# A change to a kernel

A Trainium2 kernel in Tile. Each change is traced through the code before it is run; then its result is given, and at the end why.

## The inputs

From the reference program:

~~~python
D_MODEL = 1024
BATCH = 1
SEQ = 1024
DEPTH = 1
N_META = 16
CHUNK = 128
Q_BLOCK = 128
PAD = CHUNK - N_META
D_SSD = 2 * D_MODEL
SSD_HEAD_DIM = 64
H_SSD = D_SSD // SSD_HEAD_DIM
SSD_GROUPS = 4
D_STATE = 128
CONV_K = 4
CONV_DIM = D_SSD + 2 * SSD_GROUPS * D_STATE
H_ATT = 16
ATT_HEAD_DIM = 64
D_ATT = H_ATT * ATT_HEAD_DIM
N_COLS = D_SSD + CONV_DIM + H_SSD + D_ATT + 3 * D_ATT + H_ATT + 2 * D_MODEL
EPS = 1e-6
PLE_DIM = 256
HEAD_DIM = 64
DIFF_HEADS = 4
DIFF_QK = 2 * HEAD_DIM
DIFF_V = 2 * HEAD_DIM
DIFF_WIDTH = DIFF_HEADS * DIFF_V
DIL_HEADS = 8
DIL_WIDTH = DIL_HEADS * HEAD_DIM
DIL_PATTERNS = ((128, 1), (512, 4), (2048, 16))
MIX_WIDTH = DIFF_WIDTH + DIL_WIDTH
NORM_EPS = 1e-6
MASK_VALUE = -1e30
IN_SPLIT_SIZES = (
    DIFF_HEADS * DIFF_QK,
    DIFF_HEADS * DIFF_QK,
    DIFF_WIDTH,
    DIL_WIDTH,
    DIL_WIDTH,
    DIL_WIDTH,
    MIX_WIDTH,
)
IN_WIDTH = sum(IN_SPLIT_SIZES)
_drawn_inputs = setup_inputs
def setup_inputs(seed=0):
    out = dict(first_inputs(seed))
    for name, value in second_inputs(seed + 1).items():
        if name != "x":
            out[name + "_2"] = value
    return out
def setup_inputs(seed=0):
    import zlib
    import numpy as np
    out = dict(_drawn_inputs(seed))
    spreads = {}
    factors = {'mix_norm_g_2': 6.635,
     'diff_q_norm_g_2': 8.0,
     'diff_k_norm_g_2': 8.0,
     'lambda_q1_2': 6.07,
     'lambda_k1_2': 4.399,
     'lambda_k2_2': 3.909,
     'diff_sub_norm_g_2': 8.0,
     'dil_q_norm_g_2': 8.0,
     'dil_k_norm_g_2': 8.0,
     'ple_norm_g_2': 8.0}
    for name, (base, spread) in spreads.items():
        noise = np.random.default_rng([zlib.crc32(name.encode()), seed]).standard_normal(out[name].shape)
        drawn = base * np.exp(spread * noise) if base else spread * noise
        out[name] = __import__('jax').numpy.asarray(drawn.astype(out[name].dtype))
    for name, factor in factors.items():
        out[name] = (out[name] * factor).astype(out[name].dtype)
    return out
~~~

## The kernel

This version passes the check below. Parts that the changes do not touch are left out, as marked.

~~~python
from contextlib import ExitStack
import numpy as np
import concourse.bass as bass
import concourse.tile as tile
from concourse import mybir
from concourse._compat import with_exitstack
F32 = mybir.dt.float32
F32R = mybir.dt.float32r
BF16 = mybir.dt.bfloat16
I32 = mybir.dt.int32
AF = mybir.ActivationFunctionType
ALU = mybir.AluOpType
AX = mybir.AxisListType
T = 1024
META = 16
L = T + META
# ... lines 17 to 31 left out
def _param_layout():
    off = 0
    for name, n in (("norm_pre", 8), ("mix", 8), ("ple", 8), ("conv_w", 96), ("conv_b", 24),
                    ("d_skip", 16), ("ssd_norm", 16), ("gate_bias", 16), ("dqg", 1), ("dkg", 1),
                    ("bqg", 1), ("bkg", 1), ("sub", 1), ("b48", 1), ("sgn", 1)):
        PARAM_COLS[name] = (off, off + n)
        off += n
    return off
# ... lines 40 to 43 left out
NROW = 1312
NTAB = 2112
ORDERS = ("qqqqNNvNvNzNvezzvzx",
          "qqttqfffqNtNtvNvNvNvfztezzxz",
          "fqfqqqtNftNtfvNvtvtNveNzzzzx")
RATIOS = (0.68452, 0.27895)
# ... lines 50 to 56 stand in the diff
        self.ctx, self.psx = ctx, None
        self.psum(8, 0)
        self.n = 0
        self.halfs = None
    def slot(self, name, dt=F32, w=SLOT):
        self.n += 1
        return self.big.tile([128, w], dt, tag="big", name=f"{name}_{self.n}")
    def half(self, name):
        if self.halfs is None:
            return self.slot(name, w=512)
        return self.halfs.tile([128, 512], F32, tag="half", name=name, bufs=11)
    def psum(self, one, two):
        if self.psx:
            self.psx.close()
        self.psx = self.ctx.enter_context(ExitStack())
        self.ps = self.psx.enter_context(self.tc.tile_pool(name="ps", bufs=1, space=bass.MemoryType.PSUM))
        self.one, self.two = one, two
    def bank(self):
        b = self.ps.tile([128, 512], F32, tag="bank", name="bank", bufs=self.one)
        return b
    def bank2(self):
        return self.ps.tile([128, 2, 512], F32, tag="bank2", name="bank2", bufs=self.two)
# ... lines 79 to 81 left out
    def mm3(self, ps, lh, ll, rh, rl, start, stop):
        te = self.nc.tensor
        te.matmul(ps, lh, rh, start=start, stop=False)
        te.matmul(ps, lh, rl, start=False, stop=False)
        te.matmul(ps, ll, rh, start=False, stop=stop)
    def split_sb(self, src, hi, lo, pool=False, vector=False):
        if pool:
            self.nc.gpsimd.tensor_copy(out=hi, in_=src)
        else:
            self.nc.scalar.activation(out=hi, in_=src, func=AF.Copy)
        (self.nc.vector if vector else self.nc.gpsimd).tensor_tensor(out=lo, in0=src, in1=hi.bitcast(F32), op=ALU.subtract)
    def split_ps(self, src, hi, lo, scale=1.0):
        nc = self.nc
        nc.scalar.activation(out=hi, in_=src, func=AF.Copy, scale=scale)
        if scale == 1.0:
            nc.vector.tensor_tensor(out=lo, in0=src, in1=hi.bitcast(F32), op=ALU.subtract)
        else:
            nc.vector.scalar_tensor_tensor(out=lo, in0=src, scalar=scale, in1=hi.bitcast(F32),
# ... lines 100 to 112 left out
    def _wsplit(self, i, vector=False):
        if i < len(self.wq) and i not in self.wsp:
            self._wload(i)
            raw = self.wraw.pop(i)
# ... lines 117 to 121 left out
    def strip(self, key):
# ... lines 123 to 129 left out
        hi, lo = self.wsp.pop(i)
        c = self.wq[i][1].shape[2]
        return (hi.rearrange("p (k c) -> p k c", c=c), lo.rearrange("p (k c) -> p k c", c=c))
    def project(self, key, act, pieces, consume, m=128, fine=False):
        wh, wl = self.strip(key)
        nk = wh.shape[1]
        for n, (c0, c1) in enumerate(pieces):
            ps = self.bank()
# ... lines 138 to 145 left out
    def const_loads(self):
        nc, t = self.nc, self.t
        self.cm = self.cst.tile([128, 4, 128], F32, name="cm")
        nc.sync.dma_start(out=self.cm, in_=t["cm"])
        self.ident, self.U, self.Ls = (self.cm[:, i, :] for i in range(3))
# ... lines 151 to 177 left out
    def rsqrt(self, v, pool):
# ... lines 179 to 184 left out
        E = self.nc.gpsimd if pool else V
# ... lines 186 to 196 left out
        ps = self.bank()
# ... lines 198 to 204 left out
        ps = self.bank()
# ... lines 206 to 210 left out
        ps = self.bank()
# ... lines 212 to 246 left out
        for g, c0 in (((0, 1, 2), 0), ((3, 4, 5), 272), ((6, 7, 8), 656)):
# ... lines 248 to 275 left out
    def dt_f(self):
# ... lines 277 to 282 left out
        ps = self.bank()
# ... lines 284 to 295 left out
        ps = self.bank()
        te = nc.tensor
# ... lines 298 to 321 left out
        self.d_csp = self.dr.tile([16, L], F32, name="d_csp")
# ... lines 323 to 325 left out
    def dt_ssd(self):
        nc, te, V, cst, sp = self.nc, self.nc.tensor, self.nc.vector, self.cst, self.sp
# ... lines 328 to 333 left out
        ps = self.bank()
        te.matmul(ps[:, 0:256], self.U, adt[:, 1:9, :])
        te.matmul(ps[:, 256:512], self.Ls, adt[:, 1:9, :])
# ... lines 337 to 340 left out
        ps = self.bank()
        te.matmul(ps[:16, 0:32], self.Ls[:16, :16], adt[:16, 0, :])
# ... lines 343 to 346 left out
        for g in range(2):
            ps = self.bank()
            for c in range(4):
                te.transpose(ps[:32, c * 128:(c + 1) * 128], self.acs[:, 4 * g + c, :], self.ident)
            nc.scalar.activation(out=arow[:32, g * 512:(g + 1) * 512], in_=ps[:32, :], func=AF.Copy)
# ... lines 352 to 357 left out
    def split_heads(self, src, hl, c0, c1, scale, perm=False):
        nc = self.nc
        hi, lo = (x[:, c0:c1] for x in hl)
        if perm:
            src, hi, lo = by_class(src), classes(hi), classes(lo)
        nc.scalar.activation(out=hi, in_=src, func=AF.Copy, scale=scale)
        nc.vector.scalar_tensor_tensor(out=lo, in0=src, scalar=scale, in1=hi.bitcast(F32), op0=ALU.mult,
                                       op1=ALU.subtract)
    def score_pair(self, S, q, k, start=True, stop=True):
        for n, (a, b) in enumerate(((0, 0), (0, 1), (1, 0))):
            for j in range(2):
                r = slice(64 * j, 64 * j + 64)
                self.nc.tensor.matmul(S[j], q[a][r], k[b][r], start=start and n == 0, stop=stop and n == 2)
    def v_tokens(self, vT, blocks):
# ... lines 372 to 374 left out
        for g in range(0, len(blocks), 4):
            ps = self.bank()
            for n, c0 in enumerate(blocks[g:g + 4]):
                nc.tensor.transpose(ps[:, n * 128:(n + 1) * 128], vT[:, c0:c0 + 128], self.ident)
            nc.scalar.activation(out=v[:, g * 128:g * 128 + 512], in_=ps, func=AF.Copy)
        return vv
    def v_meta(self, vT):
# ... lines 382 to 385 left out
        for j in range(2):
            a = slice(64 * j, 64 * j + 64)
# ... lines 388 to 390 left out
        vm = self.slot("vm", w=512)
        ps = self.bank()
        for t in range(4):
            nc.tensor.transpose(ps[:, t * 128:(t + 1) * 128], z[:, t], self.ident)
        nc.scalar.activation(out=vm, in_=ps, func=AF.Copy)
        return vm.rearrange("p (t c) -> p t c", c=128)
    def fox_project(self, p, st):
# ... lines 398 to 405 left out
        yield from self.project(("v", p), self.u1, PIECES_L,
                                lambda ps, c0, c1: nc.scalar.activation(out=vT[:, c0:c1], in_=ps, func=AF.Copy))
        st["vT"] = vT
    def fox_gate(self, p, st):
        zs = self.slot("zs", w=T)
        st["zs"] = zs
        yield from self.project(("za", p), self.u1, PIECES_T,
                                lambda ps, c0, c1: self.silu2(ps, zs[:, c0 - 16:c1 - 16]))
    def silu2(self, ps, out):
        nc = self.nc
        nc.scalar.activation(out=out, in_=ps, func=AF.Tanh, scale=0.5)
        nc.vector.scalar_tensor_tensor(out=out, in0=out, scalar=1.0, in1=ps, op0=ALU.add, op1=ALU.mult)
    @staticmethod
    def pipeline(n, A, B, C, pre=lambda i: None):
        yield A(0)
        yield A(1)
        for i in range(n):
            pre(i)
            if i + 2 < n:
                yield A(i + 2)
            if i + 2 == n:
                yield None
            if i:
                yield C(i - 1)
            yield B(i)
# ... lines 431 to 452 stand in the diff
            W = 16 + 128 * (i + 1)
            n = -(-W // 512)
# ... lines 455 to 507 stand in the diff
            ps = self.bank()
# ... lines 509 to 515 stand in the diff
            self.nc.scalar.activation(out=out, in_=ps, func=AF.Copy)
        else:
            self.nc.vector.tensor_copy(out=out, in_=ps)
    def conv_strip(self, j):
        nc, V = self.nc, self.nc.vector
        raw = self.slot("raw")
        nc.vector.memset(raw[:, 0:3], 0.0)
        yield from self.project(("xbc", j), self.u1, PIECES_L,
                                lambda ps, c0, c1: nc.scalar.activation(out=raw[:, 3 + c0:3 + c1], in_=ps, func=AF.Copy))
        acc = self.slot("acc")
        w = lambda k: self.cwh[:, k * 24 + j:k * 24 + j + 1]
        nc.scalar.activation(out=acc[:, :L], in_=raw[:, 3:3 + L], func=AF.Identity, scale=w(3),
                             bias=self.cwh[:, 96 + j:97 + j])
        for k in (0, 1, 2):
            V.scalar_tensor_tensor(out=acc[:, :L], in0=raw[:, k:k + L], scalar=w(k), in1=acc[:, :L], op0=ALU.mult,
                                   op1=ALU.add)
        nc.scalar.activation(out=raw[:, :L], in_=acc[:, :L], func=AF.Tanh)
        V.scalar_tensor_tensor(out=acc[:, :L], in0=raw[:, :L], scalar=1.0, in1=acc[:, :L], op0=ALU.add, op1=ALU.mult)
        return acc
    def ssd_project(self, g, st):
# ... lines 536 to 538 left out
        for q in range(4):
            a = yield from self.conv_strip(4 * g + q)
            st["x"].append(a)
    def ssd_chunks(self, g, st):
        nc, te, V, G = self.nc, self.nc.tensor, self.nc.vector, self.nc.gpsimd
        hs = slice(8 * g, 8 * g + 8)
        y = [self.slot("yq", w=T) for _ in range(4)]
# ... lines 546 to 549 left out
        def tokens(c, c0, w):
            ps = self.bank()
            for q in range(4):
                te.transpose(ps[:w, q * 128:(q + 1) * 128], st["x"][q][:, c0:c0 + w], self.ident)
            xdt = self.ph.tile([128, 512], F32, tag="xdt", name="xdt", bufs=2)
            V.tensor_tensor(out=hview(xdt[:w]), in0=hview(ps[:w]),
                            in1=self.sp[:w, c, hs].unsqueeze(2).to_broadcast([w, 8, 64]), op=ALU.mult)
            if c == 8:
                return xdt, None, None
            pb = self.bank()
            te.transpose(pb[:w, :128], st["B"][:, c0:c0 + w], self.ident)
            bt = self.ph.tile([128, 2, 128], F32R, tag="bt", name="bt", bufs=2)
            nc.scalar.activation(out=bt[:w, 0], in_=pb[:w, :128], func=AF.Copy)
            V.tensor_tensor(out=bt[:w, 1], in0=pb[:w, :128], in1=bt[:w, 0].bitcast(F32), op=ALU.subtract)
            xdd = self.ph.tile([128, 2, 512], F32R, tag="xdd", name="xdd", bufs=2)
            raw = self.slot("xr", w=512)[:w]
            G.tensor_tensor(out=hview(raw), in0=hview(xdt[:w]),
                            in1=self.dec[:w, c, hs].unsqueeze(2).to_broadcast([w, 8, 64]), op=ALU.mult)
            return xdt, (xdd, raw), bt
        def split(x, w):
            xdd, raw = x
            nc.scalar.activation(out=xdd[:w, 0], in_=raw, func=AF.Copy)
            V.tensor_tensor(out=xdd[:w, 1], in0=raw, in1=xdd[:w, 0].bitcast(F32), op=ALU.subtract)
            return xdd
        def state(bt, xdd, w):
            ps = self.bank()
            self.mm3(ps, bt[:w, 0], bt[:w, 1], xdd[:w, 0], xdd[:w, 1], True, True)
            return ps
        r8 = lambda a: a.rearrange("p (h l) -> p h l", l=128)
        def prep(c):
            c0 = 16 + 128 * c
            cols = slice(c0, c0 + 128)
            ab = self.slot("ab", w=1024)
            nc.sync.dma_start(out=ab, in_=self.d_acs[c, hs].rearrange("h l -> (h l)").partition_broadcast(128))
            xdt, xdd, bt = tokens(c + 1, c0, 128)
            ps = self.bank()
# ... lines 586 to 592 stand in the diff
                                     func=AF.Exp)
            nc.scalar.activation(out=E[:, 512:], in_=r8(ab)[:, :, 127], func=AF.Exp)
            for k in range(8):
                V.tensor_scalar(out=ab[:, k * 128:(k + 1) * 128], in0=ab[:, k * 128:(k + 1) * 128],
                                scalar1=self.acs[:, c, 8 * g + k:8 * g + k + 1], scalar2=0.0, op0=ALU.subtract,
                                op1=ALU.min)
            nc.scalar.activation(out=ab, in_=ab, func=AF.Exp)
            V.tensor_tensor(out=r8(ab), in0=r8(ab), in1=cbm.unsqueeze(1).to_broadcast([128, 8, 128]), op=ALU.mult)
            if c < 7:
                xdd = split(xdd, 128)
            return ab, E, xdt, xdd, bt
        _, xdd, bt = tokens(0, 0, 16)
# ... lines 605 to 607 left out
        ps = state(bt, xdd, 16)
        h = self.ph.tile([128, 512], F32, tag="h", name="h", bufs=2)
        nc.scalar.activation(out=h, in_=ps, func=AF.Copy)
        yield 1000
        for c in range(8):
            cols = slice(16 + 128 * c, 144 + 128 * c)
            ab, E, xdt, xdd, bt = nx
            if c < 7:
                hn = self.ph.tile([128, 512], F32, tag="h", name="h", bufs=2)
                G.tensor_tensor(out=hview(hn), in0=hview(h), in1=E[:, 512:].unsqueeze(2).to_broadcast([128, 8, 64]),
# ... lines 618 to 620 left out
            yp, yh = self.bank(), self.bank()
            for k in range(0, 8, 2):
                for e in range(2):
                    te.matmul(yp[64 * e:64 * e + 64, k * 64:k * 64 + 128], xdt[:, (k + e) * 64:(k + e + 1) * 64],
                              ab[:, (k + e) * 128:(k + e + 1) * 128])
            for k in range(0, 8, 2):
                te.matmul(yh[:, k * 64:k * 64 + 128], h[:, k * 64:k * 64 + 128], st["C"][:, cols])
            th = self.slot("th", w=512)
            V.tensor_tensor(out=th, in0=E[:, :512], in1=yh, op=ALU.mult)
            for q in range(4):
                V.scalar_tensor_tensor(out=y[q][:, c * 128:(c + 1) * 128], in0=st["x"][q][:, cols],
                                       scalar=self.pslot("d_skip")[:, 4 * g + q:4 * g + q + 1],
                                       in1=yp[:, q * 128:(q + 1) * 128], op0=ALU.mult, op1=ALU.add)
                G.tensor_tensor(out=y[q][:, c * 128:(c + 1) * 128], in0=y[q][:, c * 128:(c + 1) * 128],
                                in1=th[:, q * 128:(q + 1) * 128], op=ALU.add)
            if c < 7:
                ps = state(bt, xdd, 128)
                V.tensor_tensor(out=hn, in0=hn, in1=ps, op=ALU.add)
                h = hn
            yield 1800
    def ssd_z(self, g, st):
        st["zs"] = []
        for q in range(4):
            zs = self.slot("zq", w=T)
            st["zs"].append(zs)
            yield from self.project(("zs", 4 * g + q), self.u1, PIECES_T,
                                    lambda ps, c0, c1: self.silu2(ps, zs[:, c0 - 16:c1 - 16]))
    def ssd_gate(self, g, st):
        nc, V, G = self.nc, self.nc.vector, self.nc.gpsimd
        acc = None
        for q in range(4):
            zs, y = st["zs"][q], st["y"][q]
            V.scalar_tensor_tensor(out=y, in0=y, scalar=0.5, in1=zs, op0=ALU.mult, op1=ALU.mult)
            nc.scalar.activation(out=zs, in_=y, func=AF.Square)
            if q:
                (V if g == 3 or q == 3 else G).tensor_tensor(out=acc, in0=acc, in1=zs, op=ALU.add)
            else:
                acc = zs
# ... lines 659 to 661 left out
    def ssd_ssq(self, g, st):
        nc = self.nc
        acc = st.pop("acc")
        t, w = self.token_sums([acc[:, c] for c in (slice(0, 512), slice(512, 1024))])
        yield 6000
        ps = self.token_sums_T(t, w)
        v = self.sm.tile([128, 32], F32, tag="rsv", name="rsv", bufs=2)[:, :8]
        nc.vector.tensor_scalar(out=v.rearrange("p (j b) -> p b j", j=2), in0=ps[:, :, :, 2], scalar1=1.0 / 512,
                                scalar2=EPS, op0=ALU.mult, op1=ALU.add)
# ... lines 671 to 684 left out
    def gates(self, ms):
        nc = self.nc
        for m in ms:
            gt = self.slot("gt", w=T)
            yield from self.project(
                ("g", m), self.u1, PIECES_T,
                lambda ps, c0, c1: nc.scalar.activation(out=gt[:, c0 - 16:c1 - 16], in_=ps, func=AF.Tanh, scale=0.5,
                                                        bias=self.gbh[:, m:m + 1]))
            nc.sync.dma_start(out=self.d_gate[m], in_=gt)
    def load_y(self, g):
# ... lines 695 to 698 left out
        def load(k):
            raw = self.slot("yl", w=T)
            if g >= 2:
                nc.sync.dma_start(out=raw, in_=self.d_yssd[4 * (g - 2) + k])
                if k == 0:
                    rs[0] = self.slot("rb", w=T)
                    nc.sync.dma_start(out=rs[0], in_=self.d_rs[g - 2].partition_broadcast(128))
                rb = rs[0]
            else:
                p = 4 * g + k
                rb = self.slot("rb", w=T)
                nc.sync.dma_start(out=raw, in_=self.d_yatt[p])
                for j in range(2):
                    nc.sync.dma_start(out=rb[64 * j:64 * j + 64], in_=self.d_rl[2 * p + j].partition_broadcast(64))
            raws.append((raw, rb))
# ... lines 714 to 717 left out
        for k in range(4):
# ... lines 719 to 725 left out
                V.tensor_tensor(out=raw, in0=raw, in1=rb, op=ALU.mult)
            hi, lo = self.slot("yh", F32R, T), self.slot("yl", F32R, T)
            nc.scalar.activation(out=hi, in_=raw, func=AF.Copy)
            V.tensor_tensor(out=lo, in0=raw, in1=hi.bitcast(F32), op=ALU.subtract)
            out.append((hi, lo))
            raws[k] = raw = rb = None
# ... lines 732 to 738 stand in the diff
            nx = None
            if g == 4:
                wide = self.wide_rows(t["w_out"], 0, wo)
            gen = self.load_y(g + 1) if g < 5 else iter(())
            for m in range(8):
                gt = self.slot("gt", w=T)
# ... lines 745 to 752 left out
                for hf in range(2):
                    c = slice(512 * hf, 512 * hf + 512)
                    a = A[m][:, c]
                    ps = self.bank()
# ... lines 757 to 759 left out
                    V.scalar_tensor_tensor(out=dst, in0=gt[:, c], scalar=1.0, in1=ps, op0=ALU.add, op1=ALU.mult)
                    if g:
                        V.tensor_tensor(out=a, in0=a, in1=dst, op=ALU.add)
                    if g == 5:
                        s = self.slot("mg", F32R, 1024)
                        nc.scalar.activation(out=s[:, :512], in_=a, func=AF.Copy, scale=0.5)
# ... lines 766 to 769 left out
        del A, nx, gt, a, s, dst
        MARK("w_out")
        post = self.slot("post", w=D)
        nc.sync.dma_start(out=post, in_=t["rows"][ROW_POST[0]:ROW_POST[1]].partition_broadcast(128))
        self.u2t = [None, None]
        proj = [[None] * 4 for _ in range(2)]
        xs = []
        def load_x(n):
            xs.append(self.slot("xres", w=D))
            nc.sync.dma_start(out=xs[-1], in_=t["x"][n * 128:(n + 1) * 128])
        def finish(hf):
            self.u2t[hf] = [self.slot("u2", F32R, 1024) for _ in range(KD)]
            self.normed_T(proj[hf], self.pslot("mix"), self.u2, hf * 512)
            proj[hf] = None
        for hf, i, ch, ps in self.wide_product(t["w_out"], mg, wo):
# ... lines 785 to 787 left out
            nc.scalar.activation(out=pr[:, ch * 512:(ch + 1) * 512], in_=ps, func=AF.Copy)
# ... lines 789 to 798 left out
            x = xs.pop(0)
# ... lines 800 to 803 left out
            ss = self.sm.tile([128, 2], F32, tag="ss", name="ss", bufs=4)
# ... lines 805 to 807 left out
            V.tensor_tensor(out=x, in0=x, in1=pr, op=ALU.add)
# ... lines 809 to 857 left out
        ps = self.token_sums_T(t, w)
# ... lines 859 to 865 left out
        for i, (_, r, _) in enumerate(parts):
# ... lines 867 to 888 left out
    def pair_project(self, n, st, q, tail=iter(()), fin=iter(()), fin2=iter(())):
# ... lines 890 to 913 left out
        def value():
            vT = st["vT"] = self.slot("vT")
            def v_out(ps, c0, c1):
                if dil:
                    out, ps = classes(vT[:, :T])[:, :, c0 // 4:c1 // 4], by_class(ps)
                else:
                    out = vT[:, c0:c1]
                nc.scalar.activation(out=out, in_=ps, func=AF.Copy)
            return self.project((kind + "v", p), self.u2, HALVES, v_out, fine=True)
        def gate():
            zs = st["zs"] = self.slot("zs2", w=T)
            return self.project(("z", n), self.u2, HALVES, lambda ps, c0, c1: self.silu2(ps, zs[:, c0:c1]), fine=True)
        parts = dict(q=lambda: q, t=lambda: tail, f=lambda: fin, e=lambda: fin2, v=value, z=gate,
                     N=norms, x=lambda: self.v_by_tokens(n, st))
        on = {}
# ... lines 929 to 934 left out
    def v_by_tokens(self, n, st):
        vT = st.pop("vT")
        st["v"] = self.v_tokens(vT, [128 * b for b in range(8)])
        if n >= 4:
            st["vx"] = self.v_more(vT)
            next(st["vx"])
        yield
    def pair_finish(self, n, st):
        nc, V = self.nc, self.nc.vector
        y, zs = st["y"], st["zs"]
# ... lines 945 to 947 left out
        rb = self.slot("rb", w=T)
        if n < 4:
            nc.scalar.activation(out=rb, in_=y, func=AF.Square)
            V.scalar_tensor_tensor(out=y, in0=y, scalar=self.subg, in1=zs, op0=ALU.mult, op1=ALU.mult)
            yield 3000
            t, w = self.token_sums([rb[:, c] for c in (slice(0, 512), slice(512, 1024))])
            yield 3000
            ps = self.token_sums_T(t, w)
            v = self.sm.tile([128, 32], F32, tag="rsv", name="rsv", bufs=2)[:, :8]
# ... lines 957 to 959 left out
            V.tensor_scalar(out=v, in0=v, scalar1=EPS, scalar2=None, op0=ALU.add)
# ... lines 961 to 963 left out
        else:
            V.scalar_tensor_tensor(out=y, in0=y, scalar=0.5, in1=zs, op0=ALU.mult, op1=ALU.mult)
# ... lines 966 to 968 left out
        for j in range(nh):
            nc.sync.dma_start(out=rb[w * j:w * j + w], in_=self.d_rl2[n, j].partition_broadcast(w))
# ... lines 971 to 973 left out
        else:
            V.tensor_tensor(out=by_class(y), in0=by_class(y), in1=classes(rb), op=ALU.mult)
        nc.sync.dma_start(out=self.d_y2[n], in_=y)
        yield 100
    def scores(self, st, i, bias, scale, lsums):
        nc = self.nc
        o = 896 - 128 * i
        S = [self.bank2() for _ in range(2)]
        for c in range(2):
            self.score_pair([x[:, c, :] for x in S], [x[:, i * 128:(i + 1) * 128] for x in st["q"]],
                            [x[:, c * 512:(c + 1) * 512] for x in st["k"]])
        P = []
        for j in range(2):
            N = self.slot("N", w=T)
            mn = self.sm.tile([128, 3], F32, tag="mn", name="mn", bufs=4)
            nc.vector.tensor_tensor_reduce(
                out=N, in0=bias[:, o:o + 1024], in1=S[j].rearrange("p a b -> p (a b)"), scale=scale, scalar=HUGE,
                op0=ALU.add, op1=ALU.min, accum_out=mn[:, 0:1])
            nc.scalar.activation(out=N, in_=N, func=AF.Exp, scale=-1.0, bias=mn[:, 0:1], accum_out=lsums[j])
            P.append(N)
        return P
    def diff_attend(self, p, st):
        nc, te, V = self.nc, self.nc.tensor, self.nc.vector
        y = st["y"] = self.slot("yd", w=T)
        Ws, PTs, O = {}, {}, [None]
        def A(i):
            l = self.sm.tile([128, 4], F32, tag="ld", name="ld", bufs=3)
# ... lines 1001 to 1003 left out
        def pre(i):
            P, l, l0 = Ws.pop(i)
            V.reciprocal(out=l[:, 1:2], in_=l[:, 1:2])
            V.scalar_tensor_tensor(out=l[:, 1:2], in0=l[:, 1:2], scalar=self.nlam, in1=l0, op0=ALU.mult, op1=ALU.mult)
            V.scalar_tensor_tensor(out=P[0], in0=P[1], scalar=l[:, 1:2], in1=P[0], op0=ALU.mult, op1=ALU.add)
            Ws[i] = P
# ... lines 1010 to 1016 stand in the diff
            pt = PTs.pop(i)
            if i % 4 == 0:
                O[0] = self.bank()
            for b in range(8):
                te.matmul(O[0][:, (i % 4) * 128:(i % 4 + 1) * 128], st["v"][:, b, :], pt[:, b * 128:(b + 1) * 128],
                          start=b == 0, stop=b == 7)
            if i % 4 == 3:
                nc.scalar.activation(out=y[:, (i - 3) * 128:(i + 1) * 128], in_=O[0], func=AF.Copy)
            return 8 * 218
        yield from self.pipeline(8, A, B, C, pre)
    def v_more(self, vT):
# ... lines 1028 to 1031 left out
        v = classes(vT[:, :T])
        for i in range(8):
            d = dil_tile(i)
            at, e = 48 * i, slice(128, 144) if d["a"] == 0 else slice(112, 128)
# ... lines 1036 to 1047 left out
        x = self.slot("vx", w=1024)
        for h in range(2):
            ps = self.bank()
            for i in range(4):
                nc.tensor.transpose(ps[:96, i * 128:(i + 1) * 128], zr[:, 4 * h + i], self.ident)
            nc.vector.tensor_copy(out=x[:96, h * 512:(h + 1) * 512], in_=ps[:96])
        yield x
    def dil_attend(self, p, st):
# ... lines 1056 to 1062 stand in the diff
            n0, n1 = own.stop - own.start, d["nrest"]
            Ns[i] = []
            S = [(self.bank(), self.bank()) for _ in range(2)]
            q = [x[:, i * 128:(i + 1) * 128] for x in st["q"]]
            self.score_pair([s[0][:, :n0] for s in S], q, [x[:, own] for x in k])
            self.score_pair([s[1][:, :n1].rearrange("p (c e) -> p c e", e=144) for s in S], q,
                            [classes(x[:, :T])[:, d["rest"], d["span"]] for x in k])
            for j in range(2):
                N = self.slot("N", w=T)
                mn = self.sm.tile([128, 3], F32, tag="mn", name="mn", bufs=4)
                for c, (at, tab, n) in enumerate(((d["own_at"], d["tab_own"], n0), (d["rest_at"], d["tab_rest"], n1))):
                    V.tensor_tensor_reduce(
                        out=N[:, at:at + n], in0=bias[j][:, tab:tab + n], in1=S[j][c][:, :n], scale=1.0,
                        scalar=mn[:, 0:1] if c else HUGE, op0=ALU.add, op1=ALU.min, accum_out=mn[:, c:c + 1])
                nc.scalar.activation(out=N[:, :688], in_=N[:, :688], func=AF.Exp, scale=-1.0, bias=mn[:, 1:2],
                                     accum_out=self.lall[:, 4 + 2 * p + j, i:i + 1])
                Ns[i].append(N)
            return 6 * 145
        def B(i):
            d = dil_tile(i)
            if i == 0:
                st["vx"] = next(st["vx"])
            big, small = self.slot("pt", w=1024), self.slot("pt", w=512)
            more = self.sm.tile([128, 128], F32, tag="cbm", name="more", bufs=2)[:, :96]
            for j in range(2):
                N = Ns[i][j]
                x = N[:, 256:688] if d["a"] == 0 else N[:, 0:432]
                e = slice(128, 144) if d["a"] == 0 else slice(0, 16)
                V.tensor_copy(out=more[:, 48 * j:48 * j + 48].rearrange("p (c e) -> p c e", e=16),
                              in_=x.rearrange("p (c e) -> p c e", e=144)[:, :, e])
                ps = self.bank()
                for b, (_, c) in enumerate(d["blocks"][:4]):
                    te.transpose(ps[:, b * 128:(b + 1) * 128], N[:, c:c + 128], self.ident)
                self.evac(big[:, j * 512:(j + 1) * 512], ps)
                ps = None
            ps = self.bank()
            c = d["blocks"][4][1]
            for j in range(2):
                te.transpose(ps[:, j * 128:(j + 1) * 128], Ns[i][j][:, c:c + 128], self.ident)
            te.transpose(ps[:96, 256:384], more, self.ident)
            self.evac(small[:, :256], ps[:, :256])
            self.evac(small[:96, 256:384], ps[:96, 256:384])
            PTs[i] = big, small
# ... lines 1106 to 1127 stand in the diff
        lv = self.cst.tile([128, 256], F32, name="lv")
        nc.sync.dma_start(out=lv, in_=self.t["rows"][ROW_LAM[0]:ROW_LAM[1]].partition_broadcast(128))
        pr = self.cst.tile([128, 2, 64], F32, name="lpr")
        v = lv.rearrange("p (a b c) -> p a b c", a=2, b=2)
        V.tensor_tensor(out=pr, in0=v[:, :, 0, :], in1=v[:, :, 1, :], op=ALU.mult)
        s = self.cst.tile([128, 2], F32, name="lsm")
        V.tensor_reduce(out=s, in_=pr, op=ALU.add, axis=AX.X)
# ... lines 1135 to 1138 left out
        V.tensor_scalar(out=self.nlam, in0=self.lam, scalar1=LAM_INIT, scalar2=-1.0, op0=ALU.add, op1=ALU.mult)
# ... lines 1140 to 1151 left out
    def tail_loads(self, fin):
        self.wo, self.yt = [], [[None] * 8 for _ in range(2)]
# ... lines 1154 to 1163 left out
        for _ in y2:
            yield 700
    def pair_last(self, n, st):
        nc, V = self.nc, self.nc.vector
        y, zs = st["y"], st["zs"]
        l = self.lall[:, 2 * n - 4:2 * n - 2, :].rearrange("p h i -> p (h i)")
        V.reciprocal(out=l, in_=l)
        rb = self.slot("rb", w=T)
        self.rows_out(l, 16, self.d_rl2[n].rearrange("h (i t) -> (h i) t", t=128))
        for j in range(2):
            nc.sync.dma_start(out=rb[64 * j:64 * j + 64], in_=self.d_rl2[n, j].partition_broadcast(64))
        yield
        for h, (a, b) in enumerate(HALVES):
            V.scalar_tensor_tensor(out=y[:, a:b], in0=y[:, a:b], scalar=0.5, in1=zs[:, a:b], op0=ALU.mult, op1=ALU.mult)
            V.tensor_tensor(out=by_class(y[:, a:b]), in0=by_class(y[:, a:b]),
                            in1=classes(rb)[:, :, a // 4:b // 4], op=ALU.mult)
            s = self.slot("yt", F32R, 1024)
            nc.scalar.activation(out=s[:, :512], in_=y[:, a:b], func=AF.Copy)
            V.tensor_tensor(out=s[:, 512:], in0=y[:, a:b], in1=s[:, :512].bitcast(F32), op=ALU.subtract)
            self.yt[h][n] = s
    def tail(self, last):
# ... lines 1185 to 1187 left out
        begun = [self.bank() for _ in range(4)]
# ... lines 1189 to 1197 left out
        xs = [[None] * 4 for _ in range(2)]
        raw = [[None] * 4 for _ in range(2)]
        def finish(hf):
            u3[hf] = [self.slot("u3", F32R, 1024) for _ in range(KD)]
            self.normed_T(raw[hf], self.pslot("ple"), lambda k, a, b: halves(u3, k, a, b), hf * 512)
            raw[hf] = None
        ph, wp = [None, None], [[], []]
        def load_p(hf):
            ph[hf] = [None] * 2
# ... lines 1207 to 1210 left out
            def split(k, r):
                s = ph[hf][k] = self.slot("ph", F32R, 1024)
# ... lines 1213 to 1215 left out
        for hf, i, ch, ps in self.wide_product(t["w_out_2"], yt, wo, begun):
# ... lines 1217 to 1220 left out
            c = slice(ch * 512, (ch + 1) * 512)
            V.tensor_tensor(out=x[:, c], in0=x[:, c], in1=ps, op=ALU.add)
# ... lines 1223 to 1231 left out
            if ch != hf:
# ... lines 1233 to 1235 left out
                ss = self.sm.tile([128, 2], F32, tag="ss", name="ss", bufs=4)
# ... lines 1237 to 1241 left out
        def embed(hf, i, ch):
            pp[0] = self.bank()
            for k in range(2):
                h, l = halves(ph, k, hf * 512 + i * 128, hf * 512 + (i + 1) * 128)
                self.mm3(pp[0], h, l, wp[ch][k][0], wp[ch][k][1], k == 0, k == 1)
        for hf, i, ch, ps in self.wide_product(t["w_gate"], u3, wg, before=embed):
# ... lines 1248 to 1254 left out
            nc.scalar.activation(out=ga, in_=ps, func=AF.Tanh, scale=0.5)
            n = 4 * hf + i
            V.scalar_tensor_tensor(out=ga, in0=ga, scalar=1.0, in1=pp[0], op0=ALU.add, op1=ALU.mult)
            c = slice(ch * 512, (ch + 1) * 512)
            x = xs[hf][i]
            V.scalar_tensor_tensor(out=x[:, c], in0=ga, scalar=0.5, in1=x[:, c], op0=ALU.mult, op1=ALU.add)
            nc.sync.dma_start(out=self.out[0, n * 128:(n + 1) * 128, c], in_=x[:, c])
    def build(self, dbg=None, stop=None):
        nc, t = self.nc, self.t
        S = []
        W1 = t["w_in"]
        S.append(("w48", t["w48"]))
        for p in range(8):
            S += [(("k", p), W1[56 + p]), (("q", p), W1[48 + p]), (("v", p), W1[64 + p]), (("za", p), W1[40 + p])]
        for g in range(4):
            for j in (16 + g, 20 + g, 4 * g, 4 * g + 1, 4 * g + 2, 4 * g + 3):
                S.append((("xbc", j), W1[16 + j]))
            S += [(("zs", 4 * g + q), W1[4 * g + q]) for q in range(4)]
            S += [(("g", m), W1[72 + m]) for m in range(4 * g, 4 * g + 4)]
        for g in range(6):
            src, k = (t["w_pa"], 4 * g) if g < 2 else (t["w_ps"], 4 * g - 8)
            S += [(("proj", g, m), src[m, :, k:k + 4]) for m in range(8)]
        W2 = t["w_in2"]
        for n in range(8):
            kind, base, p = ("d", 0, n) if n < 4 else ("b", 12, n - 4)
            S += [((kind + x, p), W2[base + 4 * o + p]) for o, x in ((1, "k"), (0, "q"), (2, "v"))]
            S.append((("z", n), W2[24 + n]))
        self.plan(S)
        self.d_yatt = self.dr.tile([8, 128, T], F32, name="d_yatt")
        self.d_yssd = self.dr.tile([16, 128, T], F32, name="d_yssd")
        self.d_y2 = self.dr.tile([8, 128, T], F32, name="d_y2")
        self.d_gate = self.dr.tile([16, 128, T], F32, name="d_gate")
        self.d_rs = self.dr.tile([4, T], F32, name="d_rs")
        self.d_rl = self.dr.tile([16, T], F32, name="d_rl")
        self.d_rl2 = self.dr.tile([8, 2, T], F32, name="d_rl2")
        self.d_qk = self.dr.tile([8, 2, 2, T], F32, name="d_qk")
        self.d_x1 = self.dr.tile([8, 128, D], F32, name="d_x1")
        self.lall = self.cst.tile([128, 16, 8], F32, name="lall")
        phx = ExitStack()
        self.ph = phx.enter_context(self.tc.tile_pool(name="ph1", bufs=1))
        MARK("prologue")
        st = {}
# ... lines 1297 to 1304 left out
        for _ in range(3):
# ... lines 1306 to 1312 left out
        for p in range(8):
# ... lines 1314 to 1316 left out
            nx = {}
            MARK("fox_att_end")
            if p < 7:
                merge(att, self.fox_project(p + 1, nx), 2.5, lead=2000.0)
            else:
# ... lines 1322 to 1327 stand in the diff
            z = self.ssd_z(g, st)
            next(z), next(z)
            rows = self.ssd_ssq(g - 1, prev) if g else self.inv_rows(16, self.d_rl)
            side = chain(z, zipped(self.gates(ms), rows))
            merge(self.ssd_chunks(g, st), side, 2.0 if g < 3 else 1.7)
# ... lines 1333 to 1337 left out
        st.pop("x")
        ly, gt = self.load_y(0), self.gates([14, 15])
        next(ly)
        for i in range(4):
            ys = next(ly)
            next(gt)
# ... lines 1344 to 1354 stand in the diff
        sts = [{} for _ in range(8)]
        k, q = self.pair_k(0, sts[0]), self.pair_q(0, sts[0])
        next(k), next(k), next(q), next(q)
        nc.sync.dma_start(out=self.dist, in_=t["dist"])
        late()
# ... lines 1360 to 1363 left out
        for n in range(8):
# ... lines 1365 to 1371 left out
            else:
                del self.u2t
# ... lines 1374 to 1376 left out
            if n < 7:
                fin2 = self.pair_finish(n, {"y": st["y"], "zs": st["zs"]})
                self.pair_project(n + 1, sts[n + 1], self.pair_q(n + 1, sts[n + 1]), a, fin, fin2)
                fin = fin2
            else:
                last = self.pair_last(n, {"y": st["y"], "zs": st["zs"]})
# ... lines 1383 to 1386 left out
        del self.dist
        phx.close()
        MARK("tail")
        self.halfs = self.ctx.enter_context(self.tc.tile_pool(name="halfs", bufs=1))
# ... lines 1391 to 1393 left out
def by_class(x):
    return x.rearrange("p (s r) -> p r s", r=4)
def dil_tile(i):
    r, a = i // 2, i % 2
    adj = r + 1 if a == 0 else r - 1
    adj = adj if 0 <= adj < 4 else None
    rest = [c for c in range(4) if c not in (r, adj)]
    step = rest[1] - rest[0]
    rest = slice(rest[0], rest[-1] + 1, step)
    rest_ids = list(range(4))[rest]
    if a == 0:
        own = slice(256 * r, 256 * r + (400 if adj is not None else 256))
        segs = ([adj] if adj is not None else []) + rest_ids
        blocks = [(2 * r, 0), (2 * r + 1, 128)] + [(2 * c, 256 + 144 * j) for j, c in enumerate(segs)]
        own_at, rest_at = 0, own.stop - own.start
        d = [3, 2, 1, -2, -3].index(r - rest_ids[0])
        tab_own, tab_rest = 272, 672 + 144 * d
        span = slice(0, 144)
    else:
        own = slice(256 * r - (144 if adj is not None else 0), 256 * r + 256)
        segs = rest_ids + ([adj] if adj is not None else [])
        blocks = [(2 * c + 1, 144 * j + 16) for j, c in enumerate(segs)] + [(2 * r, 432), (2 * r + 1, 560)]
        own_at, rest_at = 688 - (own.stop - own.start), 0
        d = [3, 2, -1, -2, -3].index(r - rest_ids[0])
        tab_own, tab_rest = (0 if adj is not None else 144), 1392 + 144 * d
        span = slice(112, 256)
    return dict(a=a, own=own, rest=rest, nrest=144 * len(rest_ids), span=span, segs=segs, blocks=blocks,
                own_at=own_at, rest_at=rest_at, tab_own=tab_own, tab_rest=tab_rest)
# ... lines 1422 to 1425 left out
def ahead(n, load, split, depth=2):
    raws = [load(k) for k in range(min(depth, n))]
    yield
    for k in range(n):
        if k + depth < n:
            raws.append(load(k + depth))
        split(k, raws.pop(0))
# ... lines 1433 to 1440 left out
def run(g):
    for _ in g:
# ... lines 1443 to 1475 left out
def layout(i):
# ... lines 1477 to 1480 left out
    cm = np.zeros((128, 4, 128), np.float32)
# ... lines 1482 to 1541 left out
~~~

## The check

Each version is built for the chip and then run in the instruction-level simulator with its race detector on. The run must end, and the outputs must be finite and agree with the reference within bounds. A version can fail by a data race, a semaphore race, a deadlock, NaN or inf, wrong values, a read of memory that it has not written, or a refusal by the build. The simulator fills memory that was never written with NaN and refuses most reads of bytes that still belong to an earlier tile. Tile gives a tile its slot at its first write; tiles of one tag take their slots in the order in which the code first writes them, while other ready work may be reordered; a deadlock over slots is found when the kernel is built.

## Change 1, to the kernel above

~~~diff
--- before.py
+++ after.py
@@ -50,7 +50,7 @@
 class Kern:
     def __init__(self, ctx, tc, t, out):
         self.tc, self.nc, self.t, self.out = tc, tc.nc, t, out
-        self.big = ctx.enter_context(tc.tile_pool(name="big", bufs=41))
+        self.big = ctx.enter_context(tc.tile_pool(name="big", bufs=37))
         self.cst = ctx.enter_context(tc.tile_pool(name="cst", bufs=1))
         self.sm = ctx.enter_context(tc.tile_pool(name="sm", bufs=2))
         self.dr = ctx.enter_context(tc.tile_pool(name="dr", bufs=1, space=bass.MemoryType.DRAM))
@@ -431,22 +431,17 @@
         yield C(n - 1)
     def fox_attend(self, p, st):
         nc, te = self.nc, self.nc.tensor
-        cb, cm = [], []
+        cb = self.ph.tile([128, 2, L], F32, tag="cb", name="cb", bufs=1)
         for j in range(2):
-            c = self.ph.tile([128, L], F32, tag="cb", name="cb", bufs=2)
-            nc.sync.dma_start(out=c, in_=self.d_csp[2 * p + j].partition_broadcast(128))
-            cb.append(c)
-            m = self.ph.tile([128, L], F32, tag="cm", name="cmask", bufs=2)
-            nc.gpsimd.tensor_copy(out=m[:, 0:16], in_=c[:, 0:16])
-            r8 = lambda x: x[:, 16:].rearrange("p (b c) -> p b c", c=128)
-            nc.gpsimd.tensor_tensor(out=r8(m), in0=r8(c), in1=self.cm[:, 3].unsqueeze(1).to_broadcast([128, 8, 128]),
-                                    op=ALU.add)
-            cm.append(m)
+            nc.sync.dma_start(out=cb[:, j], in_=self.d_csp[2 * p + j].partition_broadcast(128))
+        cm = self.ph.tile([128, 2, L], F32, tag="cm", name="cmask", bufs=1)
+        nc.vector.tensor_copy(out=cm[:, :, 0:16], in_=cb[:, :, 0:16])
+        mask = self.cm[:, 3].unsqueeze(1).to_broadcast([128, 2, 128])
         vT = st.pop("vT")
         st["vm"] = self.v_meta(vT)
         st["v"] = self.v_tokens(vT, [16 + 128 * b for b in range(8)])
         y = self.slot("y", w=T)
-        Ns, PTs, O, M = {}, {}, [None], [None, None]
+        Ns, PTs, M = {}, {}, [None, None]
         def A(i):
             if i % 4 == 0:
                 M[i // 4] = self.ph.tile([128, 2, 128], F32, tag="bt", name="pm", bufs=2)
@@ -455,53 +450,57 @@
             w = -(-W // (2 * n)) * 2
             N = Ns[i] = [self.slot("N") for _ in range(2)]
             mn = [self.sm.tile([128, 3], F32, tag="mn", name="mn", bufs=4) for _ in range(2)]
+            own = slice(W - 128, W)
+            nc.vector.tensor_tensor(out=cm[:, :, own], in0=cb[:, :, own], in1=mask, op=ALU.add)
             for c in range(n):
                 s0, s1 = c * w, min(W, c * w + w)
                 S = [self.bank()[:, :s1 - s0] for _ in range(2)]
                 self.score_pair(S, [x[:, i * 128:(i + 1) * 128] for x in st["q"]], [x[:, s0:s1] for x in st["k"]])
                 for j in range(2):
                     nc.vector.tensor_tensor_reduce(
-                        out=N[j][:, s0:s1], in0=cm[j][:, s0:s1], in1=S[j], scale=1.0,
+                        out=N[j][:, s0:s1], in0=cm[:, j, s0:s1], in1=S[j], scale=1.0,
                         scalar=mn[j][:, c - 1:c] if c else HUGE, op0=ALU.add, op1=ALU.min, accum_out=mn[j][:, c:c + 1])
+            if i < 7:
+                nc.vector.tensor_copy(out=cm[:, :, own], in_=cb[:, :, own])
             for j in range(2):
-                if i < 7:
-                    nc.gpsimd.tensor_copy(out=cm[j][:, W - 128:W], in_=cb[j][:, W - 128:W])
                 nc.scalar.activation(out=N[j][:, :W], in_=N[j][:, :W], func=AF.Exp, scale=-1.0, bias=mn[j][:, n - 1:n],
                                      accum_out=self.lall[:, 2 * p + j, i:i + 1])
                 c = 32 * (i % 4) + 16 * j
                 nc.gpsimd.tensor_copy(out=M[i // 4][:, 0, c:c + 16], in_=N[j][:, 0:16])
             return 3 * max(W, 512) / 2.4
         def B(i):
-            PTs[i] = []
             if i % 4 == 3:
                 ps = self.bank()
                 te.transpose(ps[:, :128], M[i // 4][:, 0], self.ident)
                 nc.vector.tensor_copy(out=M[i // 4][:, 1], in_=ps[:, :128])
+            if i % 4 == 0:
+                PTs[i // 4] = [[self.ph.tile([128, 4, 512], F32, tag="pt", name="pt", bufs=4) for _ in range(2)]
+                               for _ in range(i // 4 + 1)]
+            q = slice((i % 4) * 128, (i % 4 + 1) * 128)
             for j in range(2):
-                pt = self.slot("pt", w=1024)
-                self.transposes(Ns[i][j], 16, i + 1, pt, act=True)
-                PTs[i].append(pt)
+                self.transposes(Ns[i][j], 16, i + 1, [pt[j][:, :, q] for pt in PTs[i // 4]], act=True)
             del Ns[i]
             return 2 * (i + 1) * 109
         def C(i):
-            if i % 4 == 0:
-                O[0] = self.bank()
+            if i % 4 != 3:
+                return 0
+            g = i // 4
+            pt = PTs.pop(g)
+            O = self.bank()
             for b in range(i + 1):
+                c0 = max(0, b - 4 * g) * 128
                 for j in range(2):
-                    o = O[0][64 * j:64 * j + 64, (i % 4) * 128:(i % 4 + 1) * 128]
-                    te.matmul(o, st["v"][:, b, 64 * j:64 * j + 64], PTs[i][j][:, b * 128:(b + 1) * 128],
-                              start=i % 4 == 0 and b == 0, stop=False)
-            del PTs[i]
-            if i % 4 == 3:
-                for t in range(4):
-                    te.matmul(O[0][:, t * 128:(t + 1) * 128], st["vm"][:, t], M[i // 4][:, 1], start=False, stop=t == 3)
-                c = slice((i - 3) * 128, (i + 1) * 128)
-                nc.vector.scalar_tensor_tensor(out=y[:, c], in0=O[0], scalar=0.5, in1=st["zs"][:, c], op0=ALU.mult,
-                                               op1=ALU.mult)
-            return (i + 1) * 269
+                    te.matmul(O[64 * j:64 * j + 64, c0:], st["v"][:, b, 64 * j:64 * j + 64],
+                              pt[b // 4][j][:, b % 4, c0:], start=b == 0, stop=False)
+            for t in range(4):
+                te.matmul(O[:, t * 128:(t + 1) * 128], st["vm"][:, t], M[g][:, 1], start=False, stop=t == 3)
+            c = slice((i - 3) * 128, (i + 1) * 128)
+            nc.vector.scalar_tensor_tensor(out=y[:, c], in0=O, scalar=0.5, in1=st["zs"][:, c], op0=ALU.mult,
+                                           op1=ALU.mult)
+            return (2.5 + 4 * g) * 910
         yield from self.pipeline(8, A, B, C)
         nc.sync.dma_start(out=self.d_yatt[p], in_=y)
-    def transposes(self, N, off, nb, pt, act=False):
+    def transposes(self, N, off, nb, pts, act=False):
         nc = self.nc
         for g in range(0, nb, 4):
             n = min(4, nb - g)
@@ -509,7 +508,7 @@
             for b in range(n):
                 c = off + (g + b) * 128
                 nc.tensor.transpose(ps[:, b * 128:(b + 1) * 128], N[:, c:c + 128], self.ident)
-            self.evac(pt[:, g * 128:(g + n) * 128], ps[:, :n * 128], act)
+            self.evac(pts[g // 4][:, :n], ps[:, :n * 128].rearrange("p (b c) -> p b c", c=128), act)
     def evac(self, out, ps, act=False):
         self.ev = getattr(self, "ev", 0) + 1
         if act or self.ev % 2:
@@ -586,7 +585,7 @@
             te.matmul(ps[:, :128], st["B"][:, cols], st["C"][:, cols])
             cbm = self.sm.tile([128, 128], F32, tag="cbm", name="cbm", bufs=2)
             V.tensor_tensor(out=cbm, in0=self.U, in1=ps[:, :128], op=ALU.mult)
-            E = self.ph.tile([128, 520], F32, tag="cb", name="E", bufs=2)
+            E = self.ph.tile([128, 520], F32, tag="E", name="E", bufs=2)
             for e in range(2):
                 a = slice(64 * e, 64 * e + 64)
                 nc.scalar.activation(out=r8(E[a, :512]), in_=ab[a].rearrange("p (k e l) -> p e k l", e=2, l=128)[:, e],
@@ -732,7 +731,7 @@
             yield out
     def merge_out(self, ys, late):
         nc, V, G, t = self.nc, self.nc.vector, self.nc.gpsimd, self.t
-        A = [self.slot("A", w=T) for _ in range(8)]
+        A = [self.ph.tile([128, T], F32, tag="A", name="A", bufs=8) for _ in range(8)]
         wo = []
         mg = [[None] * 8 for _ in range(2)]
         for g in range(6):
@@ -1010,7 +1009,8 @@
         def B(i):
             P = Ws.pop(i)
             pt = self.slot("pt", w=1024)
-            self.transposes(P[0], 0, 8, pt, act=True)
+            r = pt.rearrange("p (b c) -> p b c", c=128)
+            self.transposes(P[0], 0, 8, [r[:, :4], r[:, 4:]], act=True)
             PTs[i] = pt
             return 8 * 109
         def C(i):
@@ -1056,7 +1056,7 @@
         nc, te, V = self.nc, self.nc.tensor, self.nc.vector
         bias, k = st["bias"], st["k"]
         y = st["y"] = self.slot("yb", w=T)
-        Ns, PTs, O = {}, {}, [None]
+        Ns, PTs = {}, {}
         def A(i):
             d = dil_tile(i)
             own = d["own"]
@@ -1106,22 +1106,25 @@
             del Ns[i]
             return 11 * 109
         def C(i):
-            d = dil_tile(i)
-            big, small = PTs.pop(i)
-            if i % 4 == 0:
-                O[0] = self.bank()
-            q = slice((i % 4) * 128, (i % 4 + 1) * 128)
-            for b in range(5):
-                for j in range(2):
-                    c = slice(64 * j, 64 * j + 64)
-                    x = big[:, j * 512 + b * 128:j * 512 + (b + 1) * 128] if b < 4 else small[:, j * 128:(j + 1) * 128]
-                    te.matmul(O[0][c, q], st["v"][:, d["blocks"][b][0], c], x, start=b == 0, stop=False)
-            te.matmul(O[0][:, q], st["vx"][:96, i * 128:(i + 1) * 128], small[:96, 256:384], start=False, stop=True)
-            if i % 4 == 3:
-                g = i // 4
-                nc.scalar.activation(out=by_class(y)[:, 2 * g:2 * g + 2], in_=O[0].rearrange("p (r s) -> p r s", r=2),
-                                     func=AF.Copy)
-            return 5 * 269 + 216
+            if i % 4 != 3:
+                return 0
+            g = i // 4
+            O = self.bank()
+            tiles = [(t, dil_tile(t)["blocks"], *PTs.pop(t)) for t in range(i - 3, i + 1)]
+            for t, blocks, big, small in tiles:
+                q = slice((t % 4) * 128, (t % 4 + 1) * 128)
+                for b in range(5):
+                    for j in range(2):
+                        c = slice(64 * j, 64 * j + 64)
+                        x = (big[:, j * 512 + b * 128:j * 512 + (b + 1) * 128] if b < 4
+                             else small[:, j * 128:(j + 1) * 128])
+                        te.matmul(O[c, q], st["v"][:, blocks[b][0], c], x, start=t == i - 3 and b == 0, stop=False)
+            for t, _, _, small in tiles:
+                te.matmul(O[:, (t % 4) * 128:(t % 4 + 1) * 128], st["vx"][:96, t * 128:(t + 1) * 128],
+                          small[:96, 256:384], start=False, stop=t == i)
+            nc.scalar.activation(out=by_class(y)[:, 2 * g:2 * g + 2], in_=O.rearrange("p (r s) -> p r s", r=2),
+                                 func=AF.Copy)
+            return 4 * (5 * 269 + 216)
         yield from self.pipeline(8, A, B, C)
     def lam_value(self):
         nc, V = self.nc, self.nc.vector
@@ -1322,6 +1325,9 @@
                 merge(att, self.ssd_project(0, nx), 1, lead=4000.0)
             st.clear()
             st = nx
+        phx.close()
+        phx = ExitStack()
+        self.ph = phx.enter_context(self.tc.tile_pool(name="ph2", bufs=1))
         for g in range(4):
             MARK("ssd_chunk")
             ms = range(4 * g, 4 * g + (2 if g == 3 else 4))
@@ -1344,11 +1350,14 @@
         run(gt)
         del self.uh, self.ul
         phx.close()
+        phx = ExitStack()
+        self.ph = phx.enter_context(self.tc.tile_pool(name="pha", bufs=1))
         MARK("merge")
         late = self.merge_out(ys, self.ssd_last(3, st))
         del st, nx, prev
         MARK("b2proj")
         self.psum(4, 2)
+        phx.close()
         phx = ExitStack()
         self.ph = phx.enter_context(self.tc.tile_pool(name="ph3", bufs=1))
         self.dist = self.ph.tile([128, NTAB], F32, tag="tab", name="dist", bufs=3)[:, :1920]
~~~

### Trace

1. The hunks in order.
   - `big`: `bufs=41` becomes 37.
   - `fox_attend`: `cb` and `cm` become one `[128, 2, L]` tile each, bufs=1. The mask is added and removed per block on the Vector engine. `pt` leaves `big` for `ph` tag "pt", four tiles of `[128, 4, 512]`. C runs once per four blocks.
   - `transposes`: takes a list of destinations and evacuates 3-D.
   - `E`: own tag "E" instead of "cb".
   - `merge_out`: `A` moves from `big` to `ph` tag "A", 8 bufs.
   - `diff_attend` B: views of `pt` are passed as a list.
   - `dil_attend` C: runs only at i % 4 == 3, over four tiles.
   - `build`: pools ph1, ph2, pha and ph3 follow one another.

2. Mask tile. Could a score block read a wrong or unwritten `cm`? For i=0, W=144 and own is 16:144. Columns 0:16 come from the copy, and own = cb + mask is written before the reduces read 0:144. Afterwards `tensor_copy(out=cm[:, :, own], in_=cb[:, :, own])` leaves the plain values. For i=3 own is 400:528 and 16:400 holds plain cb. For i=7 own is 912:1040 and no restore is needed. All operands are SBUF and start at partition 0, which is legal on the Vector engine. The data are those of the old code.

3. `pt` in fox. Is there a read of an unwritten column? B(i) writes query columns (i % 4)*128 of key blocks 0..i. C(7) with g=1 reads block 6 from c0 = 2*128 = 256; queries 6 and 7 wrote block 6 there. Block 3 is read from c0=0, and all of queries 4..7 wrote it. For g=0, block 1 is read from 128, written by queries 1..3. The triangle matches exactly.

4. Slots of that tag: B(0) makes 2 tiles and B(4) makes 4. The pipeline yields `C(i - 1)` before `B(i)`, so C(3) pops the first two before B(4) writes four. The next pair's B(0) comes after C(7). Four bufs suffice.

5. PSUM in fox C: b=0 has c0=0 and start=True, 512 columns at partitions 0–63 and then 64–127. Each clears its own quadrants, as the Trainium skill's PSUM page describes the zero region, and later matmuls add. The `vm` matmuls then add on all 128 partitions. One output is 512 fp32, exactly one bank. Correct.

6. PSUM in dil C: start is True only at t=i-3, b=0, once for each j. That clears the bits of the whole bank in those quadrants. Tiles t=i-2.. meet clear bits in their columns and overwrite, and later blocks add. The `vx` matmuls come after every b-loop, so all their bits are set. Correct values.

7. `transposes`: for i=4, nb=5: g=0 fills `pts[0][:, :4]` and g=4 fills `pts[1][:, :1]`. The bank view `(b c)` has the same shape. In `diff_attend` the list is `[r[:, :4], r[:, 4:]]` for nb=8. Both agree.

8. Space in ph1: the addition is 4*4*512*4 = 32768 bytes. `xdt`, `xdd` and `h` now first appear in ph2, taking 4096 + 8192 + 4096 = 16384 away from ph1. `cb` and `cm` keep their bytes. `big` loses four slots; `raw[:, 3 + c0:3 + c1]` needs at least 1043 floats, 4172 bytes, so at least 16688 are gained. Net 32768 - 16384 - 16688 = -304, so ph1's printed tiles fit. pha needs 32768 for `A`, against the closed ph1's old 35072 (cb and cm 16640, bt 2048, the rest 16384) plus 16688. It fits. Which other tiles live in ph1 is in lines left out.

9. Pool lifetimes: `E`, `xdt`, `xdd` and `h` are first written after ph2 opens, because `ssd_chunks` starts after it. `A` is deleted inside `merge_out`, before pha closes. Nothing printed outlives its pool.

10. Slots of `big` in `dil_attend`. C used to pop `PTs[i]` each trip, so only two `pt` slots were live when the next A ran. Now C(0), C(1) and C(2) return 0 and pop nothing. Each B(i) makes `big, small = self.slot("pt", w=1024), self.slot("pt", w=512)`, two full slots of the shared tag. After B(3), eight are held. At loop i=4 the order is A(6), then C(3). The eight can be freed only by C(3), which comes after A(6) in that order. Ns then holds 4, 5 and 6, six slots. Together that is 14, where the old order had 8 at the same point.

11. What else is held there for n = 4..6? `self.u2t[hf] = [self.slot("u2", F32R, 1024) for _ in range(KD)]` for two halves gives 16 with KD = 8 (1024/128). They must stay, since `pair_project(n + 1, ...)` projects from `self.u2`. Current pair: `v` and `vx` (`self.slot("vx", w=1024)`), `zs2`, and the hi and lo of q and k. The allocations of `v`, q and k stand in left-out lines; if they are slots, that makes 7. `yb` takes its slot only at its first write, in C(3), so it is not counted at A(6). Sum: 16 + 7 + 14 = 37.

12. Does 37 of 37 leave room? The attention generator `a` is handed to `pair_project(n + 1, ...)`, whose parts include `t=lambda: tail`, `v=value` and `z=gate`. It therefore overlaps the next pair's work, whose q and k, `vT` and `zs2` are slots too or are split into them. `pair_finish` of the previous pair keeps its `y` and `zs` and takes `rb`. `yb` adds one at C(3). Any single one of these at A(6) makes 38. The old peak at that point was 31 with 41 slots, a margin of 10; the new margin is 0.

13. Does waiting resolve it? Slots of one tag are granted in the order of first writes. If an earlier write of the next pair has taken a slot, A(6)'s second `N` waits for a free one. The eight `pt` are freed by C(3), which comes after A(6) in code. The activation at the end of C(3) in turn needs `yb`, a further first write of the same tag queued behind `N`. The next pair's tiles are used only after this attention. That may be a cycle rather than a delay. The exact interleaving (lines 929–934 and 1365–1376) is left out, so the overshoot is strongly indicated rather than shown.

14. Other phases of `big`: fox lost its `pt` slots from `big`, which covers part of the cut there. `merge_out` lost 8 for `A`, more than the cut of 4. `diff_attend` keeps its old depth with four fewer slots. Only `dil_attend` both grows by 6 and loses 4.

15. Weighing: the mask, transposes, accumulation flags and the printed space sums hold. The one fault that emerges is slot exhaustion in `dil_attend`: 14 working slots on top of 16 `u2` and the pair's tiles, with no room for the overlapped projection. It would be met when the kernel is built, as a slot deadlock. It remains open only if the unseen lines keep q, k or the next pair's tiles out of `big`.

Verdict before the run: it deadlocks (chance of passing: 30 in 100).

### Result

The version deadlocked.

~~~text
DeadlockException: Deadlock detected!
Tile N_1348_19164 (needed by I-19166, InstCustomDveAnt from kernel.py::1074) is waiting for a slot of tag 'big' of pool 'big' (bufs=37); all of that tag's slots are held by N_1341_19076, N_1342_19081, N_1343_19102, N_1344_19107, pt_1346_19125, pt_1347_19126, qh_1320_18884, qh_1323_18906, ql_1321_18885, ql_1324_18907, rb_1322_18902, sums_1340_19058, u2_1079_15476, u2_1080_15477, u2_1081_15478, u2_1082_15479, u2_1083_15480, u2_1084_15481, u2_1085_15482, u2_1086_15483, u2_1105_15780, u2_1106_15781, u2_1107_15782, u2_1108_15783, u2_1109_15784, u2_1110_15785, u2_1111_15786, u2_1112_15787, vtok_1329 [cut]
If the tiles on a line above must be live at the same time, raise bufs= for their tag or give some of them another tag.
  line 1547, in kernel: with _tile.TileContext(nc) as tc:
~~~

## Trying a fix

In `dil_attend`, `N_1348` waits while all 37 slots are held. The visible names are four `N`, two `pt`, four q/k halves, `rb`, `sums`, sixteen `u2` and `vtok`; the list is cut. Four `N` beside one `pt` set are tiles 1 and 2 after B(0), so this is likely A(3). That is earlier than the A(6) of steps 10 to 13. The new C(0) returns 0 and frees nothing, and A(3)'s two `N` need 39. The batched C would later add six more slots. The former 41 less six `N` and two `pt` left 33 to everything else. A repair must restore that in `ph3`, keeping 37 and the batching. `N` uses 688 columns and `small` 384, so both pack tightly there; four `big` tiles leave 33 again.

~~~diff
--- before.py
+++ after.py
@@ -1069,5 +1069,5 @@
                             [classes(x[:, :T])[:, d["rest"], d["span"]] for x in k])
             for j in range(2):
-                N = self.slot("N", w=T)
+                N = self.ph.tile([128, 688], F32, tag="N", name="N", bufs=6)
                 mn = self.sm.tile([128, 3], F32, tag="mn", name="mn", bufs=4)
                 for c, (at, tab, n) in enumerate(((d["own_at"], d["tab_own"], n0), (d["rest_at"], d["tab_rest"], n1))):
@@ -1083,5 +1083,6 @@
             if i == 0:
                 st["vx"] = next(st["vx"])
-            big, small = self.slot("pt", w=1024), self.slot("pt", w=512)
+            big = self.slot("pt", w=1024)
+            small = self.ph.tile([128, 384], F32, tag="small", name="small", bufs=4)
             more = self.sm.tile([128, 128], F32, tag="cbm", name="more", bufs=2)[:, :96]
             for j in range(2):
~~~

Six `N` and four `small` suit the order A(i + 2), C(i - 1), B(i), and `big` again leaves 33 slots to the rest. `ph3` gains 6*2752 + 4*1536 = 22656 bytes; with `tab` 25344 that is 48000, below the 51456 of printed tiles in `ph1`, though left-out tiles may differ. The larger risk is the tail, which now has 37 slots where it had 41 and whose deadlock the first would have hidden. Chance of passing: 56 in 100.

The patched version passed the check.

The run bears out that the patch cures the slot deadlock, and the tail's 37 slots suffice; the patched version was not run on a chip. No run tested `bufs=37` alone, the `N` hunk alone or the `small` hunk alone. The fit of `ph3` was a guess over left-out lines. That a repair must leave 33 slots to the rest is not shown either: the message counts 31 others at the failure. The patch keeps the batching and gives up slack: with six `N`, A(i + 3) writes only once B(i) has read its pair. No other place needs mending.

## Why change 1 failed

By the check's stated terms, tiles of one tag are first written in code order. A(3) stands before C(0) in `pipeline`, so its `N` come before every later first write of tag "big". The names show that the wait is A(3)'s: `N_1341` to `N_1344` are numbered without a gap, as only A(1) and A(2) are, and `N_1348` follows `pt_1347` of B(0). C(0) itself takes no slot of "big", so that order alone does not hold it back.

The banks do not hold it back either. After `self.psum(4, 2)` tag "bank" has four buffers, but at `n == 4` a left-out line calls `self.psum(8, 0)` and makes it eight, and A(3)'s `S = [(self.bank(), self.bank()) for _ in range(2)]` takes only four. Those four come free only when the reduces have written `N`. C(0)'s `O[0] = self.bank()` in the passing version could therefore take another bank, and its matmuls could run ahead of A(3)'s reduces. The passing version had both the four further slots and the earlier read of `pt`.

With the batched C, the first `pt` pair stays until C(3), which needs B(3) and so A(3)'s `N`. That closes the cycle at the failure, and it also raises the later demand.

On a chip. The build stops while the instructions are being ordered, so no program exists and nothing reaches a chip.

On a chip. The build stops while the instructions are being ordered, so no program exists and nothing reaches a chip.

The trace in hindsight. The forecast of a slot deadlock in `dil_attend` was right. Its decisive step, step 10, holds in its count, but the failure came before that count was reached.

Step 12, "Any single one of these at A(6) makes 38", and step 13, "A(6)'s second `N`", put it too late: two `pt` were held, not eight, and the waiting tile is A(3)'s first `N`. Step 13's "The next pair's tiles are used only after this attention" is not supported either: `ORDERS` puts `N` (`norms`) between the `t` trips of the attention's tail.

The old margin of 10 in step 12 is not shown. Step 11 counts 23 slots besides `N` and `pt`, but at the failure 37 less six leaves 31. If the same 31 were held at A(6), the passing order would count 39, a margin of 2, and step 11's sum for the new order would be 45, not 37.

Steps 11 to 13 rested on left-out lines. The patched version passes with the fox, PSUM and phase-pool hunks unchanged and still 37 slots in `big`. For the check that settles the outcome of steps 2 to 9, and step 14's view that the other phases can live with the cut.

To carry over. When a change shrinks `bufs`, or makes a pipelined consumer release its inputs later, recount the shared tag from the first trips, and ask whether the producer's next tile must be granted before any release can happen.
